# A change to a kernel

A Trainium2 kernel in Tile. Each change is traced through the code before it is run; then its result is given, and at the end why.

## The inputs

From the reference program:

~~~python
D_MODEL = 1024
BATCH = 1
SEQ = 512
DEPTH = 1
N_MEM = 256
EPS = 1e-6
GLA_HEADS = 4
GLA_DK = D_MODEL // (2 * GLA_HEADS)
GLA_DV = D_MODEL // GLA_HEADS
GLA_RANK = 16
GLA_GATE_NORM = 16.0
GLA_CHUNK = 64
DSA_HEADS = 8
DSA_KV_HEADS = 2
DSA_HD = D_MODEL // DSA_HEADS
IDX_HEADS = 8
IDX_DIM = 64
TOPK_MAX = 256
Q_BLOCK = 128
REL_BUCKETS = 32
REL_MAX_DIST = 128
X_HEADS = 4
X_HD = D_MODEL // X_HEADS
N_BRANCH = 3
SPLIT_SIZES = (
    GLA_HEADS * GLA_DK,
    GLA_HEADS * GLA_DK,
    GLA_HEADS * GLA_DV,
    GLA_RANK,
    GLA_HEADS * GLA_DV,
    DSA_HEADS * DSA_HD,
    DSA_KV_HEADS * DSA_HD,
    DSA_KV_HEADS * DSA_HD,
    IDX_HEADS * IDX_DIM,
    IDX_DIM,
    IDX_HEADS,
    DSA_HEADS * DSA_HD,
    X_HEADS * X_HD,
    X_HEADS * X_HD,
    N_BRANCH * D_MODEL,
)
W_IN_COLS = 11352
kernel_name = "hybrid_gla_dsa_memxattn_gated_merge"
_drawn_inputs = setup_inputs
def setup_inputs(seed: int = 0) -> dict:
    key = jax.random.key(seed)
    ks = jax.random.split(key, 16)
    D = D_MODEL
    def w(k, shape, fan_in):
        return jax.random.normal(k, shape, jnp.float32) * (fan_in ** -0.5)
    def gain(k, shape):
        return 1.0 + 0.05 * jax.random.normal(k, shape, jnp.float32)
    return {
        "x": jax.random.normal(ks[0], (BATCH, SEQ, D), jnp.float32),
        "mem": jax.random.normal(ks[1], (BATCH, N_MEM, D), jnp.float32),
        "g_pre": gain(ks[2], (DEPTH, D)),
        "g_post": gain(ks[3], (DEPTH, D)),
        "g_mem": gain(ks[4], (DEPTH, D)),
        "w_in": w(ks[5], (DEPTH, D, W_IN_COLS), D),
        "w_gla_a_up": w(ks[6], (DEPTH, GLA_RANK, GLA_HEADS * GLA_DK), GLA_RANK),
        "b_gla_a": 0.1 * jax.random.normal(ks[7], (DEPTH, GLA_HEADS * GLA_DK), jnp.float32),
        "g_gla": gain(ks[8], (DEPTH, GLA_DV)),
        "rel_bias": 0.5 * jax.random.normal(ks[9], (REL_BUCKETS, DSA_HEADS), jnp.float32),
        "w_mem_kv": w(ks[10], (DEPTH, D, 2 * X_HEADS * X_HD), D),
        "w_gla_out": w(ks[11], (DEPTH, GLA_HEADS * GLA_DV, D), GLA_HEADS * GLA_DV),
        "w_dsa_out": w(ks[12], (DEPTH, DSA_HEADS * DSA_HD, D), DSA_HEADS * DSA_HD),
        "w_x_out": w(ks[13], (DEPTH, X_HEADS * X_HD, D), X_HEADS * X_HD),
        "w_o": w(ks[14], (DEPTH, D, D), D),
    }
def setup_inputs(seed=0):
    import zlib
    import numpy as np
    out = dict(_drawn_inputs(seed))
    spreads = {}
    factors = {'g_mem': 8.0, 'w_gla_a_up': 5.002, 'b_gla_a': 8.0, 'g_gla': 8.0, 'rel_bias': 6.899}
    for name, (base, spread) in spreads.items():
        noise = np.random.default_rng([zlib.crc32(name.encode()), seed]).standard_normal(out[name].shape)
        drawn = base * np.exp(spread * noise) if base else spread * noise
        out[name] = __import__('jax').numpy.asarray(drawn.astype(out[name].dtype))
    for name, factor in factors.items():
        out[name] = (out[name] * factor).astype(out[name].dtype)
    return out
~~~

## The kernel

This version passes the check below. Parts that the changes do not touch are left out, as marked.

~~~python
import math
from contextlib import ExitStack
import numpy as np
import concourse.bass as bass
import concourse.tile as tile
from concourse import mybir
from concourse._compat import with_exitstack
F32 = mybir.dt.float32
F32R = mybir.dt.float32r
U8 = mybir.dt.uint8
AF = mybir.ActivationFunctionType
OP = mybir.AluOpType
AX = mybir.AxisListType
D = 1024
T = 512
M = 256
KT = 8
EPS = 1e-6
FMAX = 3.4028234663852886e38
FILL = -3.0e38
OFF = {}
_o = 0
# ... lines 23 to 27 left out
PAIRS = []
def _pair(name, a, b):
    PAIRS.append((name, a, b))
# ... lines 31 to 42 left out
NORMAL = ("gv", "dv")
PIDX = {n: i for i, (n, _, _) in enumerate(PAIRS)}
@with_exitstack
def trunk(ctx, tc, x, x_t, mem, w_in, w_c, w_kv, w_out, w_o, cols, g_mem, g_post, w_up, rel, onehot, out):
    nc = tc.nc
    pe, act, dve, pool, sp = nc.tensor, nc.scalar, nc.vector, nc.gpsimd, nc.sync
    const = ctx.enter_context(tc.tile_pool(name="const", bufs=1))
    keep = ctx.enter_context(tc.tile_pool(name="keep", bufs=1))
    wp = ctx.enter_context(tc.tile_pool(name="wp", bufs=1))
    wk = ctx.enter_context(tc.tile_pool(name="wk", bufs=1))
    sm = ctx.enter_context(tc.tile_pool(name="sm", bufs=24))
    ps = ctx.enter_context(tc.tile_pool(name="ps", bufs=1, space=bass.MemoryType.PSUM))
    dr = ctx.enter_context(tc.tile_pool(name="dr", bufs=1, space=bass.MemoryType.DRAM))
    NW2 = 19
    PSB = {"mm": 2, "at": 3, "tp": 2, "ac": 1}
    def psum(tag, name):
        return ps.tile([128, 512], F32, name=name, tag=tag, bufs=PSB[tag])
    def s8(name, n):
        return sm.tile([128, n], F32, name=name, tag="sm", padded_shape=[128, 8])
    def w2(name, dt=F32, n=512):
        return wk.tile([128, n], dt, name=name, tag="w2", bufs=NW2)
    def w4(name, dt=F32, n=1024):
        return wk.tile([128, n], dt, name=name, tag="w4", bufs=4)
    def k2(tag, name, dt=F32, n=512):
        return keep.tile([128, n], dt, name=name, tag=tag, bufs=8)
    def kv4(name, shape, dt):
        return keep.tile([128] + shape, dt, name=name, tag="kva", bufs=4)
    def f(ap):
        return ap.bitcast(F32)
    def high(hi, src, scale=1.0):
        act.activation(hi, src, AF.Copy, scale=scale)
    def low(lo, src, hi, scale=1.0):
        if isinstance(scale, float) and scale == 1.0:
            dve.tensor_tensor(lo, src, f(hi), op=OP.subtract)
        else:
            dve.scalar_tensor_tensor(lo, src, scale, f(hi), op0=OP.mult, op1=OP.subtract)
    def split(hi, lo, src, scale=1.0):
        high(hi, src, scale)
        low(lo, src, hi, scale)
    def mm3(o, lh, ll, rh, rl, first=True, last=True):
        pe.matmul(o, lh, rh, start=first, stop=False)
        pe.matmul(o, lh, rl, start=False, stop=False)
        pe.matmul(o, ll, rh, start=False, stop=last)
    chunks, loads = [], []
    def add_chunks(src, normal, n=2):
        loads.append([src, n, None])
        for i in range(n):
            chunks.append([len(loads) - 1, i, normal, None])
    state = {"load": 0, "split": 0}
    def load_next(parts=1):
        if state["load"] == len(loads):
            return
        e = loads[state["load"]]
        state["load"] += 1
        src, n, _ = e
        e[2] = wp.tile([128, n, 1024], F32, name="wraw", tag="wraw", bufs=2)
        for i in range(parts):
            c = slice(i * n // parts, (i + 1) * n // parts)
            sp.dma_start(e[2][:, c], src[:, c])
    def chunk_shape(normal):
        if normal is None:
            return [128, 2, 512], "p (k m) -> p k m", dict(m=512)
        if normal:
            return [128, 2, 4, 128], "p (c k m) -> p c k m", dict(c=2, m=128)
        return [128, KT, 128], "p (k m) -> p k m", dict(m=128)
    def split_next(dst=None):
        c = state["split"]
        state["split"] += 1
        li, i, normal, _ = chunks[c]
        shape, pat, kw = chunk_shape(normal)
        if dst is None:
            dst = [wp.tile(shape, F32R, name=n, tag=n, bufs=4) for n in ("whi", "wlo")]
        src = loads[li][2][:, i].rearrange(pat, **kw)
        high(dst[0], src)
        late.append((low, (dst[1], src, dst[0])))
        chunks[c][3] = dst
        if i == loads[li][1] - 1:
            load_next()
    late = []
    def flush():
        while late:
            fn, a = late.pop(0)
            fn(*a)
    def need(c, now=False):
        while state["split"] <= min(c, len(chunks) - 1):
            split_next()
        if now:
            flush()
    units, slots = [], {}
    where = {}
    def unit(name, quarter, done):
        where[name] = len(units)
        units.append((quarter, done))
    def at(name, s, fn, *a):
        slots.setdefault(4 * where[name] + s, []).append((fn, a))
    def unit_t(name, rhs, done, n=T):
        c = len(units)
        o = []
        def quarter(q):
            if q == 0:
                o.append(psum("mm", name))
            wh, wl = chunks[c][3]
            for k in (2 * q, 2 * q + 1):
                rh, rl = rhs(k)
                mm3(o[0][:, :n], wh[:, k], wl[:, k], rh, rl, k == 0, k == KT - 1)
        unit(name, quarter, lambda: done(o[0]))
    def unit_n(name, first, lhs, tiles, done):
        o = []
        def quarter(q):
            if q == 0:
                o.append(psum("mm", name))
            n = len(tiles)
            for i in range(2 * n * q, 2 * n * q + 2 * n):
                j, k = divmod(i, KT)
                wh, wl = chunks[first + k // 4][3]
                ah, al = lhs(k, tiles[j])
                mm3(o[0][:, 256 * j:256 * j + 256], ah, al, wh[:, :, k % 4], wl[:, :, k % 4],
                    k == 0, k == KT - 1)
        unit(name, quarter, lambda: done(o[0]))
    hh = keep.tile([128, KT, T], F32R, name="hh", tag="hh")
    hl = keep.tile([128, KT, T], F32R, name="hl", tag="hl")
    def h_rhs(k):
        return hh[:, k], hl[:, k]
    def h_lhs(k, tt):
        t = slice(128 * tt, 128 * tt + 128)
        return hh[:, k, t], hl[:, k, t]
    gh, gl = [], []
    def g_rhs(k):
        return gh[k], gl[k]
    def g_lhs(k, tt):
        t = slice(128 * tt, 128 * tt + 128)
        return gh[k][:, t], gl[k][:, t]
    def win_t(name, done, **kw):
        add_chunks(w_in[PIDX[name]], False)
        for i in range(2):
            unit_t(f"{name}.{i}", kw.get("rhs", h_rhs), lambda p, i=i: done(i, p), kw.get("n", T))
    def win_n(name, done, lhs=h_lhs):
        add_chunks(w_in[PIDX[name]], True)
        first = len(units)
        for i in range(2):
            unit_n(f"{name}.{i}", first, lhs, (2 * i, 2 * i + 1), lambda p, i=i: done(i, p))
    ident = const.tile([128, 128], F32)
    pool.memset(ident, 1.0)
    pool.affine_select(ident, ident, pattern=[[1, 128]], compare_op=OP.is_equal, fill=0.0,
                       base=0, channel_multiplier=-1)
    mhalf = const.tile([128, 8], F32)
    pool.memset(mhalf, -0.5)
    zeros = w2("zeros", F32R)
    dve.memset(f(zeros), 0.0)
    rmask = k2("yl", "rmask")
    pool.memset(rmask, 1.0)
    pool.memset(rmask.rearrange("p (c s) -> p c s", s=64)[:, :, 0:1], 0.0)
    uph = k2("yl", "uph", F32R)
    pool.memset(f(uph), 0.0)
    ar = k2("yl", "ar", F32R)
    pool.memset(f(ar), 0.0)
    cmask_f = w2("cmask_f", n=128)
    pool.memset(cmask_f, 1.0)
    pool.affine_select(cmask_f, cmask_f, pattern=[[1, 128]], compare_op=OP.is_ge, fill=0.0,
                       base=0, channel_multiplier=-1)
    cmask = const.tile([128, 128], U8)
    attz = const.tile([128, 4, 128], F32)
    pool.memset(attz, 0.0)
    maskadd = [const.tile([128, 128 * (b + 1)], F32, name=f"madd{b}") for b in range(4)]
    pool.memset(maskadd[0], 0.0)
    pool.affine_select(maskadd[0], maskadd[0], pattern=[[-1, 128]], compare_op=OP.is_ge,
                       fill=-1e30, base=0, channel_multiplier=1)
    col = const.tile([128, 14], F32)
    ba, ggla, gpre = col[:, 0:4], col[:, 4:6], col[:, 6:14]
    def rstd_of(v, n):
        r = s8("rstd", n)
        pool.tensor_tensor(r, v, mhalf[:, :n], op=OP.pow)
        return r
    def norm_sq(xt, xn):
        ss = s8("ss", 2)
        for i in range(2):
            act.activation(xn[i], xt[i], AF.Square, scale=1.0 / 32, accum_out=ss[:, i:i + 1])
        return ss
    def norm_scale(xt, xn, ss, g):
        v = s8("var", 1)
        dve.scalar_tensor_tensor(v, ss[:, 0:1], EPS, ss[:, 1:2], op0=OP.add, op1=OP.add)
        r = rstd_of(v, 1)
        for i in range(2):
            dve.scalar_tensor_tensor(xn[i], xt[i], r[:, 0:1], g[i], op0=OP.mult, op1=OP.mult)
    def norm_turn(xn, dst, tags=("tp", "tp")):
        pts = []
        for i in range(2):
            p = psum(tags[i], "xps")
            for j in range(4):
                pe.transpose(p[:, 128 * j:128 * j + 128], xn[i][:, 128 * j:128 * j + 128], ident)
            pts.append(p.rearrange("p (k t) -> p k t", k=4))
            high(dst(i)[0], pts[i])
        return lambda: [low(dst(i)[1], pts[i], dst(i)[0]) for i in range(2)]
    R = {}
    def dv_done(tt, p):
        split(R["dvh"][:, tt], R["dvl"][:, tt], p[:, :256], R["rstd"][:, tt:tt + 1])
    win_n("dv", None)
    def dv_half(half, po):
        wh, wl = chunks[half][3]
        for p, ks in ((0, (0, 1)), (0, (2, 3)), (1, (0, 1, 2, 3)), (2, (0, 1, 2, 3))):
            for k in ks:
                for tt in range(4):
                    ah, al = g_lhs(4 * half + k, tt)
                    pe.matmul(po[tt][:, :256], al if p == 1 else ah, (wl if p == 2 else wh)[:, :, k],
                              start=half + p + k == 0, stop=(half, p, k) == (1, 2, 3))
    def rstd_row():
        p = psum("tp", "rps")
        for tt in range(4):
            pe.matmul(p[:, 128 * tt:128 * tt + 128], R["rstd"][:, tt:tt + 1].to_broadcast([128, 128]),
                      ident, start=True, stop=True)
        R["row"] = w2("row")
        act.activation(R["row"], p, AF.Copy)
    def h_norm(k):
        xt = R["xt"][k // 2][:, k % 2]
        dve.scalar_tensor_tensor(xt, xt, gpre[:, k:k + 1], R["row"], op0=OP.mult, op1=OP.mult)
        split(hh[:, k], hl[:, k], xt)
    def pc_done(o):
        p = w2("pc")
        dve.tensor_tensor(p, o, R["row"], op=OP.mult)
        ikh, ikl = k2("yl", "ikh", F32R), k2("yl", "ikl", F32R)
        alow = k2("yl", "alow")
        high(ar[64:80], p[64:80])
        act.activation(alow[64:128], p[64:128], AF.Copy)
        high(ikh[0:64], p[0:64])
        low(ikl[0:64], p[0:64], ikh[0:64])
        sp.dma_start(f(ar[32:48]), f(ar[64:80]))
        sp.dma_start(f(ikh[64:128]), f(ikh[0:64]))
        sp.dma_start(f(ikl[64:128]), f(ikl[0:64]))
        R.update(ikh=ikh, ikl=ikl, alow=alow)
    def gate_operands():
        alow, up = R["alow"], R["upraw"]
        t = w2("at_", F32R)
        high(t[96:112], alow[96:112])
        low(ar[96:112], alow[96:112], t[96:112])
        high(uph[64:80], up[64:80])
        high(uph[96:112], up[96:112])
        high(t[32:48], up[32:48])
        low(uph[32:48], up[32:48], t[32:48])
    iw = const.tile([128, 4, 8], F32)
    def turn_iw():
        p = psum("tp", "iwps")
        for tt in range(4):
            pe.transpose(p[:, 64 * tt:64 * tt + 64],
                         R["alow"][64:128, 128 * tt:128 * tt + 128], ident[64:128, 64:128])
        act.activation(iw, p[:, 0:256].rearrange("p (t c) -> p t c", t=4)[:, :, 16:24], AF.Copy,
                       scale=(8.0 ** -0.5) * (64.0 ** -0.5))
    add_chunks(w_c, False, 1)
    unit_t("pc", g_rhs, pc_done)
    GV = {}
    def gv_done(h, i, p):
        if i == 0:
            GV[h] = [w4(n, F32R).rearrange("p (t d) -> p t d", t=4) for n in ("vh", "vl")]
        vh, vl = GV[h]
        if h == 0:
            for j in range(2):
                tt = 2 * i + j
                split(vh[:, tt], vl[:, tt], p[:, 256 * j:256 * j + 256], R["rstd"][:, tt:tt + 1])
            return
        split(vh[:, 2 * i:2 * i + 2], vl[:, 2 * i:2 * i + 2], p.rearrange("p (t d) -> p t d", t=2))
    win_n("gv0", lambda i, p: gv_done(0, i, p), g_lhs)
    def gate_log(h):
        if h == 0:
            R["e"] = [kv4("ebig", [2, 512], F32) for _ in range(2)]
            R["m"] = []
        p = psum("at", "pla")
        pe.matmul(p, uph[:, 128 * h:128 * h + 128], ar, start=True, stop=True)
        e = R["e"][h // 2][:, h % 2]
        act.activation(e, p, AF.Abs, bias=ba[:, h:h + 1])
        m = w2("la_m")
        dve.tensor_scalar(m, p, ba[:, h:h + 1], 0.0, op0=OP.add, op1=OP.min)
        act.activation(e, e, AF.Exp, scale=-1.0)
        R["m"].append(m)
    cum = []
    def gate_ln(i):
        act.activation(R["e"][i], R["e"][i], AF.Ln, bias=1.0)
    def gate_sum(h):
        m = R["m"][h]
        dve.tensor_tensor(m, m, R["e"][h // 2][:, h % 2], op=OP.subtract)
        c = k2("yh", f"cum{h}")
        dve.tensor_tensor_scan(c, rmask, m, 0.0, op0=OP.mult, op1=OP.add)
        cum.append(c)
    for k in range(8):
        at(("pc", "gv0.0")[k // 4], k % 4, h_norm, k)
    at("gv0.0", 0, gate_operands)
    at("gv0.0", 2, turn_iw)
    for h in range(4):
        at("gv0.1", h, gate_log, h)
    iqs = []
    def iq_done(i, p):
        ev, od = k2("acc", "iqe", F32R, 384), k2("acc", "iqo", F32R, 384)
        high(ev[0:64], p[0:64, :384])
        high(od[64:128], p[64:128, :384])
        l = w2("iql", F32R, 384)
        low(l[0:64], p[0:64, :384], ev[0:64])
        low(l[64:128], p[64:128, :384], od[64:128])
        sp.dma_start(f(ev[64:128]), f(l[0:64]))
        sp.dma_start(f(od[0:64]), f(l[64:128]))
        iqs.extend([ev, od])
    for i in range(2):
        win_t(f"iq{i}", iq_done, n=384, rhs=lambda k: (hh[:, k, 128:512], hl[:, k, 128:512]))
    at("iq0.0", 2, gate_ln, 0)
    at("iq0.0", 3, gate_ln, 1)
    def score(b, h):
        n = 128 * (b + 1)
        sc = maskadd[b]
        qsl = slice(128 * (b - 1), 128 * b)
        p = psum("at", "pis")
        pe.matmul(p[:, :n], iqs[h][:, qsl], R["ikh"][:, :n], start=True, stop=False)
        pe.matmul(p[:, :n], iqs[h][:, qsl], R["ikl"][:, :n], start=False, stop=True)
        r = w2("relu")
        act.activation(r[:, :n], p[:, :n], AF.Relu)
        if h == 0:
            dve.tensor_scalar(sc, r[:, :n], iw[:, b, 0:1], None, op0=OP.mult)
        else:
            dve.scalar_tensor_tensor(sc, r[:, :n], iw[:, b, h:h + 1], sc, op0=OP.mult, op1=OP.add)
        if h == 7:
            pool.affine_select(sc[:, 128 * b:n], sc[:, 128 * b:n], pattern=[[-1, 128]],
                               compare_op=OP.is_ge, fill=FILL, base=0, channel_multiplier=1)
    M8 = {}
    def topk_max():
        for b in range(1, 4):
            M8[b] = s8("m8", 8)
            dve.max(out=M8[b], in_=maskadd[b])
    def topk_drop():
        for b in range(1, 4):
            dve.match_replace(out=maskadd[b], in_to_replace=M8[b], in_values=maskadd[b],
                              imm_value=-FMAX)
    def topk_mask():
        for sc in maskadd[1:]:
            dve.tensor_scalar(sc, sc, -FMAX, -1e30, op0=OP.not_equal, op1=OP.mult)
    SKEW = 128 * 641
    bs = dr.tile([8, 640], F32, name="bs")
    bd = dr.tile([8, SKEW], F32, name="bd")
    def bias_load():
        R["oh"] = w4("oh", n=640)
        sp.dma_start(R["oh"][0:32], onehot)
    def bias_rows():
        brow = w4("brow", n=640)
        for c0, c1 in ((0, 512), (512, 640)):
            p = psum("at", "prel")
            pe.matmul(p[0:8, :c1 - c0], R["relt"], R["oh"][0:32, c0:c1], start=True, stop=True)
            act.activation(brow[0:8, c0:c1], p[0:8, :c1 - c0], AF.Copy)
        sp.dma_start(bs, brow[0:8, 0:640])
    def bias_spread():
        sp.dma_start(bd.rearrange("h (p m) -> h p m", m=641)[:, :, 0:640],
                     bs[:, None, :].to_broadcast([8, 128, 640]))
    acc = [None] * 8
    yh = [None] * 8
    yl = [None] * 8
    zs = {}
    def y_split(i, y):
        yh[i], yl[i] = k2("yh", f"yh{i}", F32R), k2("yl", f"yl{i}", F32R)
        split(yh[i], yl[i], y)
    def z_done(name, i, p):
        th = w2("th")
        act.activation(th, p, AF.Tanh, scale=0.5)
        dve.scalar_tensor_tensor(th, th, 1.0, p, op0=OP.add, op1=OP.mult)
        zs[name, i] = th
    def z_units(name):
        win_t(name, lambda i, p: z_done(name, i, p))
    gth = {}
    def gate_done(b, j, p):
        th = w2("gth")
        act.activation(th, p, AF.Tanh, scale=0.5)
        gth[b, j] = th
    def gate_units(b, jp):
        win_t(f"gate{b}{jp}", lambda i, p: gate_done(b, 2 * jp + i, p))
    def out_done(b, j, p):
        th = gth[b, j]
        if b == 0:
            acc[j] = k2("acc", f"acc{j}")
            dve.scalar_tensor_tensor(acc[j], th, 1.0, p, op0=OP.add, op1=OP.mult)
        else:
            dve.scalar_tensor_tensor(th, th, 1.0, p, op0=OP.add, op1=OP.mult)
            dve.tensor_tensor(acc[j], acc[j], th, op=OP.add)
    def out_units(b, jp):
        add_chunks(w_out[4 * b + jp], False)
        for i in range(2):
            j = 2 * jp + i
            unit_t(f"out{b}{j}", lambda k: (yh[k], yl[k]), lambda p, j=j: out_done(b, j, p))
    def c8(ap):
        return ap.rearrange("p (c s) -> p c s", s=64)
    G = [dict() for _ in range(4)]
    def gla_pair(h, name, n):
        if h:
            return [k2("acc", name + e, F32R, n) for e in "hl"]
        if name == "q2":
            return [w2(name + e, F32R, n) for e in "hl"]
        t = kv4(name, [2, 512], F32R)
        return t[:, 0, :n], t[:, 1, :n]
    def gla_exps(h):
        g, c = G[h], cum[h]
        eb, enb, et = w2("eb"), w2("enb"), w2("et")
        dve.tensor_tensor(c8(et), c8(c)[:, :, 63:64].to_broadcast([128, 8, 64]), c8(c),
                          op=OP.subtract)
        act.activation(eb, c, AF.Exp, scale=1.0 / 16)
        act.activation(enb, c, AF.Exp, scale=-1.0 / 16)
        act.activation(et, et, AF.Exp, scale=1.0 / 16)
        dec = c8(eb)[:, :, 63]
        pd = s8("pd", 4)
        dve.tensor_tensor(pd, dec[:, 0:8:2], dec[:, 1:8:2], op=OP.mult)
        g.update(eb=eb, enb=enb, et=et, pd=pd)
    def gla_q(h, p):
        g = G[h]
        eb = g["eb"]
        qd = w2("qd")
        dve.scalar_tensor_tensor(qd, p, 128.0 ** -0.5, eb, op0=OP.mult, op1=OP.mult)
        q2 = w2("q2", n=384)
        act.activation(c8(q2)[:, 0:6:2], c8(qd)[:, 2:8:2], AF.Copy)
        dve.tensor_tensor(c8(q2)[:, 1:6:2], c8(qd)[:, 3:8:2],
                          c8(eb)[:, 2:8:2, 63:64].to_broadcast([128, 3, 64]), op=OP.mult)
        q2h, q2l = gla_pair(h, "q2", 384)
        split(q2h, q2l, q2)
        g.update(qd=qd, q2h=q2h, q2l=q2l)
    def gla_k(h, p):
        g = G[h]
        kd, kte, kk = w2("kd"), w2("kte", n=256), w2("kk", n=384)
        et, eb = g["et"], g["eb"]
        dve.tensor_tensor(kd, p, g["enb"], op=OP.mult)
        dve.tensor_tensor(c8(kte), c8(p)[:, 0:8:2], c8(et)[:, 0:8:2], op=OP.mult)
        kk3 = kk.rearrange("p (c s) -> p c s", s=128)
        dve.tensor_tensor(kk3[:, :, 64:128], c8(p)[:, 1:6:2], c8(et)[:, 1:6:2], op=OP.mult)
        dve.tensor_tensor(kk3[:, :, 0:64], c8(kte)[:, 0:3],
                          c8(eb)[:, 1:6:2, 63:64].to_broadcast([128, 3, 64]), op=OP.mult)
        g.update(kd=kd, kte=kte, kk=kk)
    def gla_att(h, half):
        g = G[h]
        if half == 0:
            g["pa"] = psum("at", "pa")
        pa, qd = g["pa"], g["qd"]
        for p in (2 * half, 2 * half + 1):
            s = slice(128 * p, 128 * p + 128)
            pe.matmul(pa[:, s], g["kd"][:, s], qd[:, s], start=True, stop=True,
                      skip_group_check=True)
            pe.matmul(pa[0:64, 128 * p + 64:128 * p + 128], g["kte"][:, 64 * p:64 * p + 64],
                      qd[:, 128 * p + 64:128 * p + 128], start=True, stop=True,
                      skip_group_check=True)
        if half:
            dve.copy_predicated(attz, cmask[:, None, :].to_broadcast([128, 4, 128]),
                                pa.rearrange("p (a b) -> p a b", b=128))
            ah, al = [t.rearrange("p (a b) -> p a b", b=128) for t in gla_pair(h, "a", 512)]
            split(ah, al, attz)
            g.update(ah=ah, al=al)
    def gla_turn_k(h):
        g = G[h]
        tk = psum("tp", "tk")
        for p in range(3):
            pe.transpose(tk[:, 128 * p:128 * p + 128], g["kk"][:, 128 * p:128 * p + 128], ident)
        kkh, kkl = gla_pair(h, "kk", 384)
        split(kkh, kkl, tk[:, :384])
        g.update(kkh=kkh, kkl=kkl, S=[None])
    def gla_state(h, p):
# ... lines 495 to 499 left out
        S = w2("S", n=256)
# ... lines 501 to 514 left out
        on = g["on"]
        po = psum("at", "po")
# ... lines 517 to 535 left out
    def gla_y(h, i):
        to = psum("tp", "to")
        on = G[h]["on"]
        for p in range(4):
            pe.transpose(to[:, 128 * p:128 * p + 128],
                         on[:, 256 * p + 128 * i:256 * p + 128 * i + 128], ident)
        y = zs[f"gz{h}", i]
        dve.scalar_tensor_tensor(y, to, ggla[:, i:i + 1], y, op0=OP.mult, op1=OP.mult)
        y_split(2 * h + i, y)
# ... lines 545 to 550 left out
    Q = [dict() for _ in range(4)]
    def dk_done(i, p):
        if i == 0:
            R["kh"], R["kl"] = kv4("kh", [2, 512], F32R), kv4("kl", [2, 512], F32R)
        split(R["kh"][:, i], R["kl"][:, i], p)
    def dq_done(hp, i, p):
        qh, ql = w2("dqh", F32R), w2("dql", F32R)
        split(qh, ql, p, 128.0 ** -0.5)
        Q[hp][i] = qh, ql
    def dsa_start(hp):
        q = Q[hp]
        q["toe"] = [w2("toe") for _ in range(2)]
        for i in range(2):
            sp.dma_start(q["toe"][i], bass.AP(tensor=bd.tensor,
                                              offset=bd.offset + (2 * hp + i) * SKEW + 127,
                                              ap=[[640, 128], [1, 512]]))
        q["y"] = [w2("ydsa") for _ in range(2)]
    def dsa_bias(hp, c):
        qb, i = divmod(c, 2)
        n = 128 * (qb + 1)
        bm = w2("bm")
        pool.tensor_tensor(bm[:, :n], Q[hp]["toe"][i][:, 384 - 128 * qb:512], maskadd[qb], op=OP.add)
        Q[hp]["bm", c] = bm
# ... lines 574 to 603 left out
    def dsa_low(hp, c):
        qb, i = divmod(c, 2)
        q = Q[hp]
        pth, ptl = q["pt", qb]
        low(ptl[:, :qb + 1, i], q["tp", c], pth[:, :qb + 1, i])
    def dsa_norm(hp, c):
        n = 128 * (c // 2 + 1)
        bm = Q[hp]["bm", c]
        rc = s8("rc", 1)
        dve.reciprocal(rc, Q[hp]["su", c])
        dve.tensor_scalar(bm[:, :n], bm[:, :n], rc[:, 0:1], None, op0=OP.mult)
# ... lines 615 to 620 left out
        po = psum("ac", "pov")
# ... lines 622 to 628 left out
    def dsa_end(hp, i):
        y_split(2 * hp + i, Q[hp]["y"][i])
    def dsa_schedule(hp, name, step):
        def put(s, fn, *a):
            at(name, s, fn, hp, *a)
        put(-3, dsa_start)
        for c in range(8):
            put(4 + step * c, dsa_norm, c)
        for c in range(8):
            s = 2 + step * c
            put(max(s - 2, 1), dsa_bias, c)
            put(s, dsa_probs, c)
            put(s + 5, dsa_turn, c)
            put(s + 7, dsa_low, c)
            if c % 2:
                put(s + 9, dsa_out, c // 2)
# ... lines 645 to 654 left out
    def mem_load():
        gm = w4("gm")
        sp.dma_start(gm, bass.AP(tensor=g_mem.tensor, offset=g_mem.offset, ap=[[0, 128], [1, D]]))
        R["gm"] = gm
        R["mt"] = []
        for tt in range(2):
            mt = w4("mt")
            sp.dma_start(mt, mem[128 * tt:128 * tt + 128])
            R["mt"].append(mt)
        for i in range(2):
            mh.append(kv4(f"mh{i}", [4, 256], F32R))
            ml.append(kv4(f"ml{i}", [4, 256], F32R))
    def mem_sq(tt):
        xt = [R["mt"][tt][:, 512 * i:512 * i + 512] for i in range(2)]
        xn = [w2("xn") for _ in range(2)]
        R["mx", tt] = xt, xn, norm_sq(xt, xn)
    def mem_scale(tt):
        xt, xn, ss = R["mx", tt]
        norm_scale(xt, xn, ss, [R["gm"][:, 512 * i:512 * i + 512] for i in range(2)])
    def mem_turn(tt):
        t = slice(128 * tt, 128 * tt + 128)
        norm_turn(R["mx", tt][1], lambda i: (mh[i][:, :, t], ml[i][:, :, t]))()
    X = [dict() for _ in range(4)]
    def xq_done(h, i, p):
        qh, ql = w2("xqh", F32R), w2("xql", F32R)
        split(qh, ql, p, 1.0 / 16)
        X[h][i] = qh, ql
    def mk_done(h, i, p):
        if i == 0:
            X[h]["mk"] = w2("mkh", F32R), w2("mkl", F32R)
        a, b = X[h]["mk"]
        split(a[:, 256 * i:256 * i + 256], b[:, 256 * i:256 * i + 256], p[:, :256])
    def mv_done(h, i, p):
        if i == 0:
            X[h]["mv"] = w2("mvh", F32R), w2("mvl", F32R)
        a, b = X[h]["mv"]
        split(a[:, 256 * i:256 * i + 256], b[:, 256 * i:256 * i + 256], p[:, :256])
    def m_rhs(k):
        return mh[k // 4][:, k % 4], ml[k // 4][:, k % 4]
    def m_lhs(k, i):
        s = slice(128 * i, 128 * i + 128)
        return mh[k // 4][:, k % 4, s], ml[k // 4][:, k % 4, s]
    def xq_units(h):
        win_t(f"xq{h}", lambda i, p: xq_done(h, i, p))
    def mkv_units(h):
        add_chunks(w_kv[h], False)
        for i in range(2):
            unit_t(f"mk{h}.{i}", m_rhs, lambda p, i=i: mk_done(h, i, p), M)
        add_chunks(w_kv[4 + h], True)
        first = len(units)
        for i in range(2):
            unit_n(f"mv{h}.{i}", first, m_lhs, (i,), lambda p, i=i: mv_done(h, i, p))
    def x_logits(h, i, j):
        c = X[h]
        if j == 0:
            c["lg", i] = psum("at", "xlg")
        lg = c["lg", i]
        mkh, mkl = c["mk"]
# ... lines 713 to 716 left out
        if j:
            nm = s8("xnm", 2)
            dve.tensor_reduce(nm, lg.rearrange("p (t m) -> p t m", t=2), axis=AX.X, op=OP.max,
                              negate=True)
            e, su = w2("xe"), s8("xsu", 2)
            for j in range(2):
# ... lines 723 to 725 left out
    def x_norm(h, i):
        e, su = X[h]["e", i]
        rc = s8("xrc", 2)
        dve.reciprocal(rc, su)
        for j in range(2):
            dve.tensor_scalar(e[:, 256 * j:256 * j + 256], e[:, 256 * j:256 * j + 256],
                              rc[:, j:j + 1], None, op0=OP.mult)
    def x_turn(h, i):
        c = X[h]
        e = c["e", i][0]
        if i == 0:
            c["pt"] = [w4(n, F32R).rearrange("p (m t) -> p m t", m=2) for n in ("xpth", "xptl")]
        pth, ptl = c["pt"]
        tp = psum("tp", "xtp")
        for m in range(2):
            for j in range(2):
                pe.transpose(tp[:, 256 * m + 128 * j:256 * m + 128 * j + 128],
                             e[:, 256 * j + 128 * m:256 * j + 128 * m + 128], ident)
        t = slice(256 * i, 256 * i + 256)
        split(pth[:, :, t], ptl[:, :, t], tp.rearrange("p (m t) -> p m t", m=2))
    def x_out(h, i):
        c = X[h]
        pth, ptl = c["pt"]
        mvh, mvl = c["mv"]
        po = psum("ac", "xpo")
        for m in range(2):
            vsl = slice(256 * m + 128 * i, 256 * m + 128 * i + 128)
            mm3(po, mvh[:, vsl], mvl[:, vsl], pth[:, m], ptl[:, m], m == 0, m == 1)
        y = zs[f"xz{h}", i]
        dve.tensor_tensor(y, po, y, op=OP.mult)
        y_split(2 * h + i, y)
    xq_units(0)
# ... lines 758 to 773 left out
    out_units(2, 3)
    mg = [None] * 8
    def merged(j):
        mg[j] = w2(f"mgh{j}", F32R), w2(f"mgl{j}", F32R)
        split(mg[j][0], mg[j][1], acc[j], 0.25)
    F = {}
    def fin_load():
        F["g"] = [w2("gp") for _ in range(2)]
        for i in range(2):
            sp.dma_start(F["g"][i], bass.AP(tensor=g_post.tensor, offset=g_post.offset + 512 * i,
                                            ap=[[0, 128], [1, 512]]))
        F["x"] = []
        for tt in range(4):
            xt = w4("xres")
            sp.dma_start(xt, x[128 * tt:128 * tt + 128])
            F["x"].append(xt)
        F["o"] = [kv4(f"osb{t}", [1024], F32) for t in range(4)]
        F["ss"] = [s8(f"ssq{t}", 2) for t in range(4)]
        F["w"] = [keep.tile([128, 4, 1024], F32R, name=f"wB{n}", tag=n) for n in ("hh", "hl")]
    def fin_done(half, tt, p):
        hsl = slice(512 * half, 512 * half + 512)
        o, ss = F["o"][tt], F["ss"][tt]
        sq = w2("sq")
        act.activation(sq, p, AF.Square, scale=1.0 / 32, accum_out=ss[:, half:half + 1])
        if half:
            v = s8("var", 1)
            dve.scalar_tensor_tensor(v, ss[:, 0:1], EPS, ss[:, 1:2], op0=OP.add, op1=OP.add)
            r = rstd_of(v, 1)
        dve.tensor_tensor(o[:, hsl], p, F["g"][half], op=OP.mult)
        if half:
            for i in range(2):
                isl = slice(512 * i, 512 * i + 512)
                dve.scalar_tensor_tensor(o[:, isl], o[:, isl], r[:, 0:1], F["x"][tt][:, isl],
                                         op0=OP.mult, op1=OP.add)
                (sp, act)[i].dma_start(out[128 * tt:128 * tt + 128, isl], o[:, isl])
    def fin_unit(half, tt):
        first = wo_first + 4 * half
        o = []
        def quarter(q):
            if q == 0:
                o.append(psum("mm", "pfin"))
            t = slice(128 * tt, 128 * tt + 128)
            wh, wl = chunks[first + q][3]
            for k in (2 * q, 2 * q + 1):
                mm3(o[0], mg[k][0][:, t], mg[k][1][:, t], wh[:, k % 2], wl[:, k % 2],
                    k == 0, k == KT - 1)
        unit(f"fin{half}{tt}", quarter, lambda: fin_done(half, tt, o[0]))
    wo_first = len(chunks)
    for i in range(4):
        add_chunks(w_o[i], None)
    for half in range(2):
        for tt in range(4):
            fin_unit(half, tt)
    def split_b(i):
        split_next([w[:, i].rearrange("p (k m) -> p k m", m=512) for w in F["w"]])
    for i in range(24):
        at("gqk0.0", 2+i, score, 1 + i // 8, i % 8)
    for h in range(4):
        at("iq0.1", 1 + 4 * h, gate_sum, h)
    at("gqk0.0", 0, gla_exps, 0)
    for h in range(1, 4):
        at(f"gz{h - 1}.1", 0, gla_exps, h)
    for h in range(4):
        z = f"gz{h}"
        if h == 0:
            at(z + ".0", 0, gla_att, h, 0)
            at(z + ".0", 1, gla_att, h, 1)
            at(z + ".0", 2, gla_turn_k, h)
            for p in range(3):
                at(z + ".1", 2*p, gla_state, h, p)
            after = 6
        else:
            v = f"gv{h}"
            at(v + ".1", 0, gla_att, h, 0)
            at(v + ".1", 1, gla_att, h, 1)
            at(v + ".1", 2, gla_turn_k, h)
            for p in range(3):
                at(z + ".0", 2+p, gla_state, h, p)
            after = 2
        at(z + ".1", after, gla_out, h, 0)
        at(z + ".1", after + 2, gla_out, h, 1)
        at(z + ".1", after + 10, gla_y, h, 0)
        at(z + ".1", after + 12, gla_y, h, 1)
    for i in range(16):
        at("gv1.0", 2 + 7 * i, topk_max)
        at("gv1.0", 5 + 7 * i, topk_drop)
    at("gv1.0", 2 + 7 * 16, topk_mask)
    at("iq0.0", 0, bias_load)
    at("iq1.0", 1, bias_rows)
    at("gz1.0", 0, bias_spread)
    dsa_schedule(0, "gate02.0", 3)
    for i in range(2):
        at("dq1.0", i, dsa_end, 0, i)
    for hp in range(1, 4):
        dsa_schedule(hp, f"dz{hp}.1", 2)
        for i in range(2):
            at(f"dz{hp}.1", 26 + i, dsa_end, hp, i)
    at("gate12.0", 0, mem_load)
    for tt in range(2):
        at("out14", 4 * tt, mem_sq, tt)
        at("out14", 4 * tt + 2, mem_scale, tt)
        at("out14", 4 * tt + 5, mem_turn, tt)
    for h in range(4):
        n = f"mv{h}.0"
        for i in range(2):
            for j in range(2):
                at(n, 1 + 4 * i + 2 * j, x_logits, h, i, j)
        at(n, 5, x_norm, h, 0)
        at(n, 9, x_norm, h, 1)
        at(n, 9, x_turn, h, 0)
        at(n, 11, x_turn, h, 1)
        at(n, 13 if h == 0 else 17, x_out, h, 0)
        at(n, 15 if h == 0 else 19, x_out, h, 1)
    at("out24", 1, fin_load)
    for j in range(7):
        at(f"out2{j + 1}", 1, merged, j)
    at("fin00", 0, merged, 7)
    for i in range(4):
        at(f"fin0{i}", 1, split_b, i)
    with tc.manual_schedule():
        R["xt"] = [w4(f"xt{k}").rearrange("p (k t) -> p k t", k=2) for k in range(4)]
        xs = [kv4(f"x{tt}", [1024], F32) for tt in range(4)]
        act.dma_start(col, cols)
        wdv = wp.tile([128, 2, 1024], F32, name="wraw", tag="wraw", bufs=2)
        loads[0][2] = wdv
        state["load"] = 1
        for half in range(2):
            sp.dma_start(wdv[:, half], loads[0][0][:, half])
            for k in (2 * half, 2 * half + 1):
                sp.dma_start(R["xt"][k], x_t[:, 2 * k:2 * k + 2])
        sp.dma_start(xs[0], x[0:128])
        sp.dma_start(xs[1], x[128:256])
        load_next()
        sp.dma_start(xs[2], x[256:384])
        sp.dma_start(xs[3], x[384:512])
        R["upraw"] = w2("upraw")
        for r0 in (32, 64, 96):
            sp.dma_start(R["upraw"][r0:r0 + 16], w_up)
        R["relt"] = const.tile([32, 8], F32, name="relt")
        sp.dma_start(R["relt"], rel)
        warm = s8("warm", 1)
        act.activation(warm[0:1], f(zeros)[0:1, 0:1], AF.Square)
        idle = psum("ac", "idle")
        for i in range(12):
            pe.matmul(idle, zeros[:, 0:128], zeros, start=True, stop=True)
        po = [psum(t, "dvps") for t in ("mm", "mm", "at", "at")]
        for half in range(2):
            need(half, True)
            for k in range(4 * half, 4 * half + 4):
                gh.append(k2("yh", f"gh{k}", F32R))
                gl.append(k2("acc", f"gl{k}", F32R))
                split(gh[k], gl[k], R["xt"][k // 2][:, k % 2], gpre[:, k:k + 1])
            dv_half(half, po)
        ss, v = s8("ss", 4), s8("var", 4)
        for tt in range(4):
            act.activation(xs[tt], xs[tt], AF.Square, scale=1.0 / 32, accum_out=ss[:, tt:tt + 1])
        dve.tensor_scalar(v, ss, EPS, None, op0=OP.add)
        R["rstd"] = const.tile([128, 4], F32, name="rstd")
        pool.tensor_tensor(R["rstd"], v, mhalf[:, :4], op=OP.pow)
        rstd_row()
        need(2, True)
        R["dvh"], R["dvl"] = kv4("dvh", [4, 256], F32R), kv4("dvl", [4, 256], F32R)
        for tt in range(4):
            dv_done(tt, po[tt])
        dve.tensor_copy(cmask, cmask_f)
        need(3, True)
        for u in range(2, len(units)):
            quarter, done = units[u]
            for s in range(4):
                quarter(s)
                flush()
                if s == 1 and u < wo_first:
                    need(u + 2)
                if s == 3 and u + 2 < wo_first and chunks[u + 2][2]:
                    need(u + 3)
                if s == 2 and u == wo_first - 1 or s == 0 and u == wo_first:
                    need(u + 3, True)
                if s == 3:
                    done()
                for fn, a in slots.pop(4 * u + s, []):
                    fn(*a)
        for k in sorted(slots):
            for fn, a in slots[k]:
                fn(*a)
def _bucket(d):
    d = max(d, 0)
    if d < 16:
        return d
    return min(31, 16 + int(math.log(d / 16.0) / math.log(8.0) * 16))
def _layout(inputs):
    def pairs(w, starts, normal=False):
        w4 = w.reshape(KT, 128, w.shape[1])
        r = []
        for s in starts:
            a = np.stack([w4[:, :, c:c + 128] for c in s], 0)
            if normal:
                a = a.reshape(2, 2, 4, 128, 128).transpose(3, 1, 0, 2, 4)
            else:
                a = a.transpose(2, 0, 1, 3)
            r.append(a.reshape(128, len(s), 1024))
        return np.ascontiguousarray(np.stack(r))
    w = np.asarray(inputs["w_in"])[0]
    a = {}
    a["x"] = np.ascontiguousarray(np.asarray(inputs["x"])[0])
    a["x_t"] = np.ascontiguousarray(a["x"].T.reshape(KT, 128, T).transpose(1, 0, 2))
    a["mem"] = np.ascontiguousarray(np.asarray(inputs["mem"])[0])
    a["w_in"] = np.concatenate([pairs(w, [p[1:]], p[0][:2] in NORMAL) for p in PAIRS])
# ... lines 981 to 984 left out
    wc[:, 96:112] = wc[:, 64:80]
    a["w_c"] = pairs(wc, [(0,)])[0]
    four = [(256 * j, 256 * j + 128) for j in range(4)]
    wkv = np.asarray(inputs["w_mem_kv"])[0]
    a["w_kv"] = np.concatenate([pairs(wkv, four), pairs(wkv[:, D:], four, True)])
    a["w_out"] = np.concatenate([pairs(np.asarray(inputs[n])[0], four)
                                 for n in ("w_gla_out", "w_dsa_out", "w_x_out")])
    wo = np.asarray(inputs["w_o"])[0].reshape(2, 2, 2, 128, 2, 512)
    a["w_o"] = np.ascontiguousarray(wo.transpose(4, 0, 3, 1, 2, 5).reshape(4, 128, 2, 1024))
    a["cols"] = np.ascontiguousarray(np.concatenate([
        np.asarray(inputs["b_gla_a"])[0].reshape(4, 128).T,
        np.asarray(inputs["g_gla"])[0].reshape(2, 128).T,
        np.asarray(inputs["g_pre"])[0].reshape(KT, 128).T], axis=1))
    a["g_mem"] = np.ascontiguousarray(np.asarray(inputs["g_mem"])[0:1])
    a["g_post"] = np.ascontiguousarray(np.asarray(inputs["g_post"])[0:1])
# ... lines 1000 to 1006 left out
def build(arrays):
    import concourse.bacc as bacc
    nc = bacc.Bacc("TRN2", target_bir_lowering=False, num_devices=1)
    aps = [nc.dram_tensor(n, v.shape, mybir.dt.from_np(v.dtype), kind="ExternalInput").ap()
           for n, v in arrays.items()]
    out = nc.dram_tensor("out", (T, D), F32, kind="ExternalOutput").ap()
    with tile.TileContext(nc) as tc:
        trunk(tc, *aps, out)
    return nc
def kernel(**inputs):
    from concourse.bass_utils import run_bass_kernel_spmd
    arrays = _layout(inputs)
    nc = build(arrays)
    r = run_bass_kernel_spmd(nc, [arrays], core_ids=[0])
    return r.results[0]["out"].reshape(1, T, D)
~~~

## The check

Each version is built for the chip and then run in the instruction-level simulator with its race detector on. The run must end, and the outputs must be finite and agree with the reference within bounds. A version can fail by a data race, a semaphore race, a deadlock, NaN or inf, wrong values, a read of memory that it has not written, or a refusal by the build. The simulator fills memory that was never written with NaN and refuses most reads of bytes that still belong to an earlier tile. Tile gives a tile its slot at its first write; tiles of one tag take their slots in the order in which the code first writes them, while other ready work may be reordered; a deadlock over slots is found when the kernel is built.

## Change 1, to the kernel above

~~~diff
--- before.py
+++ after.py
@@ -253,9 +253,11 @@
         R["row"] = w2("row")
         act.activation(R["row"], p, AF.Copy)
     def h_norm(k):
-        xt = R["xt"][k // 2][:, k % 2]
-        dve.scalar_tensor_tensor(xt, xt, gpre[:, k:k + 1], R["row"], op0=OP.mult, op1=OP.mult)
-        split(hh[:, k], hl[:, k], xt)
+        if k < KT:
+            xt = R["xt"][k // 2][:, k % 2]
+            dve.scalar_tensor_tensor(xt, xt, gpre[:, k:k + 1], R["row"], op0=OP.mult, op1=OP.mult)
+        if k:
+            split(hh[:, k - 1], hl[:, k - 1], R["xt"][(k - 1) // 2][:, (k - 1) % 2])
     def pc_done(o):
         p = w2("pc")
         dve.tensor_tensor(p, o, R["row"], op=OP.mult)
@@ -286,8 +288,6 @@
                          R["alow"][64:128, 128 * tt:128 * tt + 128], ident[64:128, 64:128])
         act.activation(iw, p[:, 0:256].rearrange("p (t c) -> p t c", t=4)[:, :, 16:24], AF.Copy,
                        scale=(8.0 ** -0.5) * (64.0 ** -0.5))
-    add_chunks(w_c, False, 1)
-    unit_t("pc", g_rhs, pc_done)
     GV = {}
     def gv_done(h, i, p):
         if i == 0:
@@ -300,6 +300,8 @@
             return
         split(vh[:, 2 * i:2 * i + 2], vl[:, 2 * i:2 * i + 2], p.rearrange("p (t d) -> p t d", t=2))
     win_n("gv0", lambda i, p: gv_done(0, i, p), g_lhs)
+    add_chunks(w_c, False, 1)
+    unit_t("pc", g_rhs, pc_done)
     def gate_log(h):
         if h == 0:
             R["e"] = [kv4("ebig", [2, 512], F32) for _ in range(2)]
@@ -321,27 +323,32 @@
         c = k2("yh", f"cum{h}")
         dve.tensor_tensor_scan(c, rmask, m, 0.0, op0=OP.mult, op1=OP.add)
         cum.append(c)
-    for k in range(8):
-        at(("pc", "gv0.0")[k // 4], k % 4, h_norm, k)
-    at("gv0.0", 0, gate_operands)
-    at("gv0.0", 2, turn_iw)
-    for h in range(4):
-        at("gv0.1", h, gate_log, h)
+    at("gv0.0", 0, rstd_row)
+    for tt in range(4):
+        at("gv0.0", 1 + tt // 2, lambda tt=tt: dv_done(tt, R["dvps"][tt]))
+    for k in range(9):
+        at("gv0.0", 3 + k, h_norm, k)
     iqs = []
-    def iq_done(i, p):
+    def iq_done(i, o):
+        p = w2("iqf", n=384)
+        dve.tensor_tensor(p, o[:, :384], R["row"][:, 128:512], op=OP.mult)
         ev, od = k2("acc", "iqe", F32R, 384), k2("acc", "iqo", F32R, 384)
-        high(ev[0:64], p[0:64, :384])
-        high(od[64:128], p[64:128, :384])
+        high(ev[0:64], p[0:64])
+        high(od[64:128], p[64:128])
         l = w2("iql", F32R, 384)
-        low(l[0:64], p[0:64, :384], ev[0:64])
-        low(l[64:128], p[64:128, :384], od[64:128])
+        low(l[0:64], p[0:64], ev[0:64])
+        low(l[64:128], p[64:128], od[64:128])
         sp.dma_start(f(ev[64:128]), f(l[0:64]))
         sp.dma_start(f(od[0:64]), f(l[64:128]))
         iqs.extend([ev, od])
     for i in range(2):
-        win_t(f"iq{i}", iq_done, n=384, rhs=lambda k: (hh[:, k, 128:512], hl[:, k, 128:512]))
-    at("iq0.0", 2, gate_ln, 0)
-    at("iq0.0", 3, gate_ln, 1)
+        win_t(f"iq{i}", iq_done, n=384, rhs=lambda k: (gh[k][:, 128:512], gl[k][:, 128:512]))
+    at("iq0.0", 0, gate_operands)
+    at("iq0.0", 2, turn_iw)
+    for h in range(4):
+        at("iq0.1", h, gate_log, h)
+    at("iq1.0", 0, gate_ln, 0)
+    at("iq1.0", 1, gate_ln, 1)
     def score(b, h):
         n = 128 * (b + 1)
         sc = maskadd[b]
@@ -829,7 +836,7 @@
     for i in range(24):
         at("gqk0.0", 2+i, score, 1 + i // 8, i % 8)
     for h in range(4):
-        at("iq0.1", 1 + 4 * h, gate_sum, h)
+        at("iq1.0", 2 + 2 * h, gate_sum, h)
     at("gqk0.0", 0, gla_exps, 0)
     for h in range(1, 4):
         at(f"gz{h - 1}.1", 0, gla_exps, h)
@@ -858,8 +865,8 @@
         at("gv1.0", 2 + 7 * i, topk_max)
         at("gv1.0", 5 + 7 * i, topk_drop)
     at("gv1.0", 2 + 7 * 16, topk_mask)
-    at("iq0.0", 0, bias_load)
-    at("iq1.0", 1, bias_rows)
+    at("iq0.0", 3, bias_load)
+    at("iq1.1", 1, bias_rows)
     at("gz1.0", 0, bias_spread)
     dsa_schedule(0, "gate02.0", 3)
     for i in range(2):
@@ -901,11 +908,9 @@
             sp.dma_start(wdv[:, half], loads[0][0][:, half])
             for k in (2 * half, 2 * half + 1):
                 sp.dma_start(R["xt"][k], x_t[:, 2 * k:2 * k + 2])
-        sp.dma_start(xs[0], x[0:128])
-        sp.dma_start(xs[1], x[128:256])
         load_next()
-        sp.dma_start(xs[2], x[256:384])
-        sp.dma_start(xs[3], x[384:512])
+        for tt in range(4):
+            sp.dma_start(xs[tt], x[128 * tt:128 * tt + 128])
         R["upraw"] = w2("upraw")
         for r0 in (32, 64, 96):
             sp.dma_start(R["upraw"][r0:r0 + 16], w_up)
@@ -916,27 +921,24 @@
         idle = psum("ac", "idle")
         for i in range(12):
             pe.matmul(idle, zeros[:, 0:128], zeros, start=True, stop=True)
-        po = [psum(t, "dvps") for t in ("mm", "mm", "at", "at")]
+        R["dvps"] = [psum(t, "dvps") for t in ("at", "at", "at", "ac")]
         for half in range(2):
             need(half, True)
             for k in range(4 * half, 4 * half + 4):
                 gh.append(k2("yh", f"gh{k}", F32R))
                 gl.append(k2("acc", f"gl{k}", F32R))
                 split(gh[k], gl[k], R["xt"][k // 2][:, k % 2], gpre[:, k:k + 1])
-            dv_half(half, po)
+            dv_half(half, R["dvps"])
+        need(3, True)
         ss, v = s8("ss", 4), s8("var", 4)
         for tt in range(4):
             act.activation(xs[tt], xs[tt], AF.Square, scale=1.0 / 32, accum_out=ss[:, tt:tt + 1])
+        dve.tensor_copy(cmask, cmask_f)
         dve.tensor_scalar(v, ss, EPS, None, op0=OP.add)
         R["rstd"] = const.tile([128, 4], F32, name="rstd")
         pool.tensor_tensor(R["rstd"], v, mhalf[:, :4], op=OP.pow)
-        rstd_row()
-        need(2, True)
+        need(4, True)
         R["dvh"], R["dvl"] = kv4("dvh", [4, 256], F32R), kv4("dvl", [4, 256], F32R)
-        for tt in range(4):
-            dv_done(tt, po[tt])
-        dve.tensor_copy(cmask, cmask_f)
-        need(3, True)
         for u in range(2, len(units)):
             quarter, done = units[u]
             for s in range(4):
~~~

### Trace

1. The diff, hunk by hunk.
 - `h_norm`: k runs 0..8. The multiply for k is followed by the split of k-1, on `R["xt"]`, `hh`, `hl`.
 - `pc` unit and its one-chunk load move after `gv0`. Units become dv 0 and 1, gv0.0=2, gv0.1=3, pc=4, iq0.0=5, iq0.1=6, iq1.0=7, iq1.1=8.
 - Slots: `rstd_row`, `dv_done` and nine `h_norm` calls hang from `gv0.0`. `gate_operands`, `turn_iw`, `gate_log` and `gate_ln` move to iq units.
 - `iq_done`: a new w2 tile `iqf` is the PSUM value times `R["row"]`. The iq rhs becomes `gh`/`gl` (tags yh and acc).
 - `gate_sum` moves to `iq1.0`, 2+2h. `bias_load` and `bias_rows` move later.
 - Preamble: loads reordered, `R["dvps"]` in PSUM tags at, at, at, ac, `need(3, True)` and `need(4, True)`, `cmask` copy moved, `dv_done` loop removed.

2. `h_norm` indices. k=0 does only the multiply on xt[0][:,0]. k=4 multiplies column 4 and splits column 3. k=8 fails `k < KT` and splits column 7. All eight `hh` columns are written, by 4·2+3+8, which is unit 4, s=3. `R["row"]` is written by `rstd_row` at unit 2, s=0, earlier in the code. The indices are sound.

3. Weight slots. Tag whi has 4 buffers. `need(4, True)` splits chunks 0..4 before unit 2, and chunk 4 reuses chunk 0, whose last reads are in `dv_half(0)`, earlier on PE. Unit 3 at s=1 calls `need(5)`, taking chunk 1's slot, also finished. Unit 4 takes chunk 2's slot for chunk 6, after units 2 and 3. Unit 5 splits chunk 7, unit 6 at s=1 splits chunk 8. The `need(u + 3)` branch asks `chunks[u + 2][2]`: chunks 4..8 are not normal, so nothing comes earlier. This count matters below.

4. PSUM. `dvps` takes all three "at" banks and the single "ac" bank; `idle` in "ac" is finished earlier in PE order. Who takes "at" next? `gate_log`, at unit 6. `dv_done` reads the four at unit 2, s=1 and s=2, so they are free by then. `rstd_row` and `turn_iw` use "tp", each evacuated by an activation. Nothing is held up here.

5. Values. `gh` lacks the rstd factor. `iq_done` multiplies by `R["row"][:, 128:512]`, matching the 384 columns of rhs, and `pc_done` and `gv_done` for h=0 apply it as before. `iqf` reads one PSUM input and one SBUF input on VectorE, a legal pairing. The arithmetic is right.

6. Tag w4, 4 buffers. `R["xt"]` takes all four: `R["xt"] = [w4(f"xt{k}")...for k in range(4)]`. The next w4 tiles are `vh` and `vl`, first written in `gv_done(0, 0, p)`, the `done()` of unit 2 at s=3. Are any xt free then? In the loop `done()` comes before `slots.pop(4 * u + s)`. `h_norm(0)` is itself in the slot of unit 2, s=3, so it follows `done()`. xt0 is used by h_norm 0, 1 and 2, of which the last is at unit 3, s=1. xt1 is used up to h_norm 4, xt2 to 6, xt3 to 8. All four are still owed reads when `vh` is first written.
 The chain in code order: `split(vh[:, tt], ...)` begins with `high`, an `act.activation`, which needs an xt slot. Releasing xt0 needs `split(hh[:, 0], ...)` and `split(hh[:, 1], ...)`, whose `high` are also `act.activation`, later on the same ScalarE queue. The Trainium skill states that the ScalarE queue is strict FIFO. So, if the written order is kept, ACT waits at `vh` for a read that stands behind it on ACT. Before the change h_norm 0..3 stood in the pc unit, which preceded gv0, so xt0 and xt1 were free for `vh` and `vl`.

7. Could reordering remove it? `h_norm` does not depend on `vh`, so an order that hoists it would free xt0. But all of these instructions are written under `with tc.manual_schedule():`, with the instruction order placed by hand in slots. That reads as keeping the code order; its implementation is not printed, which is the remaining doubt.

8. Tag acc, 8 buffers. `gl0..gl7` fill it. They are now rhs of iq units 5..8. `iq_done` of unit 5 writes `ev` and `od` by `k2("acc", ...)`, first by `high(ev[0:64], ...)` on ACT. Every gl is still read in units 6, 7 and 8. The write needs unit 8's matmul of column 0 to finish. Unit 8 needs chunk 8's weights, and step 3 puts that split at unit 6, s=1: `high(dst[0], src)` on ACT, behind the blocked `ev` write. That is a second cycle, ACT to PE to ACT, independent of the w4 one. Formerly iq read `hh`/`hl`, and gl was dead after gv0.

9. Tag yh, 8 buffers. `gate_sum(0)` sits at unit 7, s=2 and writes `cum0` into yh, full of `gh0..gh7`, which unit 8 still reads. The scan is on VectorE. Chunk 8's `low` was placed at unit 6, before it, and so need not stand behind this scan. However, unit 8 also needs a "mm" bank: two banks, the one of unit 6 released by `iqf` on VectorE at unit 6's done, also earlier. So this wait resolves by itself, if PE is fed. Further w2 use (row, pc, four la_m, four iqf, iql) stays below 19.

10. Remaining readers. `score` in gqk0.0 reads `iqs`, `iw`, `R["ikh"]`, all written in units 4..8. `gate_operands` at unit 5 follows `pc_done` at unit 4, s=3. `gate_ln` at unit 7 follows `gate_log` at slots 24..27. `dvh` and `dvl` take xs slots after the squares. `dsa_out` and `_layout` are partly left out and not relied on.

11. Weighing. Two slot cycles exist in the written order: `vh` against xt in w4 at unit 2, and `ev` against gl in acc at unit 5. The first is met earlier. Both concern allocation, so the build should find a deadlock over slots. Values, indices and banks otherwise look right, so a pass would need the scheduler to hoist the later ACT work past the blocked writes. The forecast is a deadlock, first at `vh` waiting for an xt slot.

Verdict before the run: it deadlocks (chance of passing: 8 in 100).

### Result

The version deadlocked.

~~~text
DeadlockException: Deadlock detected!
Tile vh_388 (needed by I-390, InstActivation from kernel.py::73) is waiting for a slot of tag 'w4' of pool 'wk' (bufs=4); all of that tag's slots are held by xt0_111, xt1_112, xt2_113, xt3_114.
Tile wraw_483 (needed by I-484, InstDMACopy from kernel.py::101) is waiting for a slot of tag 'wraw' (without tag= or offset=, a tile's tag is its name) of pool 'wp' (bufs=2); all of that tag's slots are held by wraw_302, wraw_319.
Tile pc_464 (needed by I-465, InstMatmult from kernel.py::83) is waiting for a slot of tag 'mm' of pool 'ps' (bufs=2); all of that tag's slots are held by gv0.0_324, gv0.1_395.
If the tiles on a line above must be live at the same time, raise bufs= for their tag or give some of them another tag.
  line 1021, in kernel: nc = build(arrays)
  line 1015, in build: with tile.TileContext(nc) as tc:
~~~

## Trying a fix

Steps 6 and 8 found the faults. As step 6 says, vh_388 waits on xt0_111 to xt3_114; pc_464 and wraw_483 follow from it. The repair finishes h_norm 0 to 4 before gv_done first writes vh. For step 8, PSUM values drain into iqf, and each acc pair waits for its quarter of iq1.1.

~~~diff
--- before.py
+++ after.py
@@ -328,9 +328,12 @@
         at("gv0.0", 1 + tt // 2, lambda tt=tt: dv_done(tt, R["dvps"][tt]))
     for k in range(9):
-        at("gv0.0", 3 + k, h_norm, k)
-    iqs = []
+        at("gv0.0", k // 2, h_norm, k)
+    iqs, iqf = [], []
     def iq_done(i, o):
         p = w2("iqf", n=384)
         dve.tensor_tensor(p, o[:, :384], R["row"][:, 128:512], op=OP.mult)
+        iqf.append(p)
+    def iq_split(j):
+        p = iqf[j]
         ev, od = k2("acc", "iqe", F32R, 384), k2("acc", "iqo", F32R, 384)
         high(ev[0:64], p[0:64])
@@ -350,4 +353,6 @@
     at("iq1.0", 0, gate_ln, 0)
     at("iq1.0", 1, gate_ln, 1)
+    for j in range(4):
+        at("iq1.1", j, iq_split, j)
     def score(b, h):
         n = 128 * (b + 1)
~~~

Columns 0 to 3 are split by unit 2, s=2, so two w4 slots are free for vh and vl. Quarter j of unit 8 ends the reads of gl 2j and 2j+1 just before iq_split(j) takes two acc slots. Four iqf tiles now stay live, which with row, la_m, iql and the rest keeps w2 near 16 of 19. Left-out unit order and the cum waits on yh remain the risk; a pass is likely. Chance of passing: 83 in 100.

The patched version passed the check.

The run confirms that the patched version builds and agrees with the reference in the simulator; it was not run on a chip. The patch cures the fault for the check. It gives up the one-per-step spacing of `h_norm` and holds the first three `iqf` tiles until `iq1.1`, in whose `done()` the fourth is written. The `acc` hunk was never run alone, so the pass does not prove its need. The try's count of `w2` is too high. In code order at most three `iqf` tiles are live at once, since `iq_split` 0 to 2 stand before the fourth is written. At `iq_split(0)` they make about eight live tiles with `row`, three `la_m` and one `iql`. The left-out unit order was not seen.

## Why change 1 failed

The deciding rule comes from the stated check, together with the written order that `tc.manual_schedule()` keeps on each engine: a tile gets its slot at its first write, and tiles of one tag are first written in code order. In each round of the loop `done()` precedes the slot functions, so `gv_done` writes ahead of an `h_norm` hung from the same step. In the kernel before the change, `h_norm` 0 to 3 belonged to `pc`, which preceded `gv0`, so xt0 and xt1 were free by then. After the change each of the four xt tiles still has a `high` on ScalarE that stands behind the write of `vh` on that same engine.

On a chip. The build stops while the instructions are being ordered, so no program exists and nothing reaches a chip.

The trace in hindsight. Step 6 decided it, with the tag, the waiting tile and the holders. Step 7 left open whether hoisting would rescue the order; the message settles that it did not.

Step 8 named a second cycle in `acc`, between `ev` and `gl`, closed by the split of chunk 8. The code bears it out, but it was not run alone, since the build stopped earlier and the patched version mends both. Step 9 left the `yh` wait as harmless; the patched version keeps those `gate_sum` slots and passed.

To carry over. When work that holds the last reads of a tag's tiles is moved later, place it against the next first write in that tag, counting `done()` before the slot functions of the same step. If every slot of the tag is still held, and for each holder a remaining read stands behind the write on the write's own engine, whose written order `tc.manual_schedule()` keeps, or waits for work that does, the slots deadlock. Each tile about to be written needs a slot that is free or comes free without waiting for that write: `vh` and `vl` need two, which xt0 and xt1 gave before the change.
